# A change to a kernel

A Trainium2 kernel in Tile. Each change is traced through the code before it is run; then its result is given, and at the end why.

## The inputs

From the reference program:

~~~python
D_MODEL = 1024
BATCH = 1
SEQ = 2048
DEPTH = 1
DEC_BATCH = 8
DEC_SEQ = 4
PAST_LEN = 16384
PAGE_SIZE = 128
HGRN_HEADS = 8
HGRN_DK = 128
HGRN_DV = 128
HGRN_FDIM = HGRN_HEADS * HGRN_DK
HGRN_WIDTH = HGRN_HEADS * HGRN_DV
MLSTM_HEADS = 4
MLSTM_DH = 256
MLSTM_WIDTH = MLSTM_HEADS * MLSTM_DH
D_MIX = HGRN_WIDTH + MLSTM_WIDTH
CONV_WIDTH = 4
QKV_BLOCK = 4
CHUNK = 64
EPS = 1e-6
IN_SIZES = (HGRN_FDIM, HGRN_FDIM, HGRN_WIDTH, HGRN_WIDTH, MLSTM_WIDTH, MLSTM_WIDTH, MLSTM_WIDTH, MLSTM_HEADS, MLSTM_HEADS)
W_IN_COLS = sum(IN_SIZES)
SPLIT_IDX = tuple(int(s) for s in np.cumsum(IN_SIZES)[:-1])
FGATE_OFFSET = W_IN_COLS - MLSTM_HEADS
kernel_name = "hymba_hgrn2_mlstm_adaln_step"
F32 = jnp.float32
_first_inputs = setup_inputs
_narrow_inputs = setup_inputs
~~~

The reference program's inputs, by name, type and shape:

~~~text
x_prompt: float32 [1, 2048, 1024]
x_sample: float32 [8, 4, 1024]
c_prompt: float32 [1, 1024]
c_sample: float32 [8, 1024]
state_hgrn: float32 [1, 8, 8, 128, 128]
state_mlstm_C: float32 [1, 8, 4, 256, 256]
state_mlstm_n: float32 [1, 8, 4, 256]
state_mlstm_m: float32 [1, 8, 4]
state_mlstm_conv: float32 [1, 8, 3, 1024]
w_ada: float32 [1, 1024, 3072]
b_ada: float32 [1, 3072]
norm_g: float32 [1, 1024]
w_in: float32 [1, 1024, 7176]
b_in: float32 [1, 7176]
hgrn_lb_logits: float32 [2, 1024]
hgrn_norm_g: float32 [1, 1024]
mlstm_conv_w: float32 [1, 4, 1024]
mlstm_conv_b: float32 [1, 1024]
mlstm_wq: float32 [1, 256, 4, 4]
mlstm_wk: float32 [1, 256, 4, 4]
mlstm_wv: float32 [1, 256, 4, 4]
mlstm_norm_g: float32 [1, 1024]
mlstm_skip: float32 [1, 1024]
w_out: float32 [1, 2048, 1024]
final_g: float32 [1024]
~~~

## The kernel

This version passes the check below. Parts that the changes do not touch are left out, as marked.

~~~python
from collections import deque
from contextlib import ExitStack
import concourse.bass as bass
import concourse.tile as tile
from concourse import mybir
from concourse._compat import with_exitstack
F32 = mybir.dt.float32
F32R = mybir.dt.float32r
I32 = mybir.dt.int32
BF16 = mybir.dt.bfloat16
AF = mybir.ActivationFunctionType
ALU = mybir.AluOpType
PSUM = bass.MemoryType.PSUM
DRAM = bass.MemoryType.DRAM
P = 128
D = 1024
KD = D // P
NPR = 2048
NSEQ = 8
SLEN = 4
NSM = NSEQ * SLEN
SEG = 512
NSEG = NPR // SEG
CH = 128
HC = CH // 2
NCH = SEG // CH
SAMPLED = (2, 1, 0, 3)
HH = 8
HM = 4
DH = 256
EPS = 1e-6
NEG = -1.0e30
LB_MIN = 0.34
XMIN = -43.0
OQ, OF, OI, OZ, OMU, OMZ, OMO, OMI = (1024 * i for i in range(8))
UNITS = {"v": ("v", OI, 0, True), "f": ("f", OF, 0, False), "F": ("f", OF, 1, False), "q": ("q", OQ, 0, False),
         "Q": ("q", OQ, 1, False), "z": ("z", OZ, 0, False), "Z": ("z", OZ, 1, False), "u": ("mu", OMU, 0, False),
         "U": ("mu", OMU, 1, False), "m": ("mz", OMZ, 0, False), "M": ("mz", OMZ, 1, False), "o": ("mo", OMO, 0, True)}
ORDER = (("vfzqFQZuUmMo", "vfqFQzuUZmMo", "vfqFQzuUmMZo", "vfqFQzZuUmMo"),
# ... lines 40 to 42 left out
ACT_SET = "natural_log_exp_and_others"
def bcast_ap(ap, n):
    return bass.AP(tensor=ap.tensor, offset=ap.offset, ap=[[0, n]] + [list(x) for x in ap.ap])
@with_exitstack
def tile_hymba_step(ctx, tc, *args):
    nc = tc.nc
    fl = ctx.enter_context(tc.tile_pool(name="flag", bufs=1))
    flag = fl.tile([1, 1], I32, name="flag")
    hymba_step(tc, flag, False, *args)
    low = nc.values_load(flag[0:1, 0:1], min_val=0, max_val=1)
    with tc.If(low > 0):
        hymba_step(tc, None, True, *args)
@with_exitstack
def hymba_step(ctx, tc, flag, halved, x_prompt, x_sample, c_prompt, c_sample, state_hgrn, state_C, state_n, state_m,
# ... lines 57 to 66 left out
    outc = ctx.enter_context(tc.tile_pool(name="outc", bufs=1))
    dram = ctx.enter_context(tc.tile_pool(name="dram", bufs=1, space=DRAM))
    con = left.enter_context(tc.tile_pool(name="con", bufs=1))
    wk_p = left.enter_context(tc.tile_pool(name="work", bufs=1))
    ring = ctx.enter_context(tc.tile_pool(name="ring", bufs=1, side="right"))
    hpool = right.enter_context(tc.tile_pool(name="hpool", bufs=1, side="right"))
    psr = ctx.enter_context(tc.tile_pool(name="psr", bufs=8, space=PSUM))
    nc.scalar.preload_act_table_set(ACT_SET)
    def act(out, in_, func, bias=0.0, scale=1.0, accum=None):
        kw = {} if accum is None else {"accum_out": accum}
        nc.scalar.activation(out, in_, func, bias=bias, scale=scale, **kw)
    def sigmoid(out, in_, bias=0.0):
        act(out, in_, AF.Exp, scale=-1.0, bias=bias)
        act(out, out, AF.Ln, bias=1.0)
        act(out, out, AF.Exp, scale=-1.0)
    vec, pool, pe, sync = nc.vector, nc.gpsimd, nc.tensor, nc.sync
    def stack_k(t, src, scale=None):
        hi, lo = t[0:NSM], t[NSM:2 * NSM]
        if scale is None:
            vec.tensor_copy(hi, src)
            vec.tensor_tensor(lo, src, hi.bitcast(F32), op=ALU.subtract)
        else:
            vec.tensor_scalar(hi, src, scale, None, op0=ALU.mult)
            vec.scalar_tensor_tensor(lo, src, scale, hi.bitcast(F32), op0=ALU.mult, op1=ALU.subtract)
        act(t[2 * NSM:4 * NSM], t[0:2 * NSM], AF.Copy)
    def stack_v(t, src):
        act(t[0:NSM], src, AF.Copy)
        act(t[NSM:2 * NSM], src, AF.Copy)
        vec.tensor_tensor(t[2 * NSM:3 * NSM], src, t[0:NSM].bitcast(F32), op=ALU.subtract)
        vec.tensor_tensor(t[3 * NSM:4 * NSM], src, t[0:NSM].bitcast(F32), op=ALU.subtract)
    def pscale(out, in_, sc):
        pool.tensor_scalar(out, in_, sc, 0.0, op0=ALU.mult, op1=ALU.add)
    def ps_tile(nm="r"):
        return psr.tile([P, 512], F32, tag="r", name=nm)
    def M(nm, w=SEG + NSM, p=P):
        return wk_p.tile([p, w], F32, tag="M", name=nm, bufs=11)
    def Bt(nm, shape):
        return wk_p.tile(shape, F32, tag="B", name=nm, bufs=9)
    def S2(nm, shape, bufs=6):
        return wk_p.tile(shape, F32, tag="S", name=nm, bufs=bufs)
    def small(nm, shape, bufs=2, dt=F32):
        return wk_p.tile(shape, dt, tag=nm, name=nm, bufs=bufs)
    jp = wk_p.tile([P, P], I32, tag="S", name="jp", bufs=6)
    pool.iota(jp, pattern=[[1, P]], base=0, channel_multiplier=-1)
    ident = outc.tile([P, P], F32, name="ident")
    vec.tensor_scalar(ident, jp, 0.0, None, op0=ALU.is_equal)
    causal = con.tile([P, P], F32, name="causal")
    vec.tensor_scalar(causal, jp, 0.0, None, op0=ALU.is_ge)
    amask = con.tile([P, P], F32, name="amask")
    vec.tensor_scalar(amask, jp, 0.0, NEG, op0=ALU.is_lt, op1=ALU.mult)
    epsc = outc.tile([P, 1], F32, name="epsc")
    vec.memset(epsc, EPS)
    one0 = con.tile([P, 3], F32, name="one0")
    vec.memset(one0, 0.0)
    vec.memset(one0[:, 0:1], 1.0)
    onesm = con.tile([P, P], F32, name="onesm")
    vec.memset(onesm, 1.0 / P)
    def onehot(n, g, nm):
        a = S2(nm + "i", [P, n]).bitcast(I32)
        pool.iota(a, pattern=[[-g, n]], base=0, channel_multiplier=1)
        lo = S2(nm + "l", [P, n])
        hi = con.tile([P, n], F32, name=nm)
        vec.tensor_scalar(lo, a, 0.0, None, op0=ALU.is_ge)
        vec.tensor_scalar(hi, a, float(g - 1), None, op0=ALU.is_le)
        vec.tensor_tensor(hi, hi, lo, op=ALU.mult)
        return hi
    oh4 = onehot(32, 4, "oh4")
    ohx = con.tile([P, NSEQ], F32, name="ohx")
    vec.tensor_reduce(ohx, oh4.rearrange("p (r b) -> p b r", b=NSEQ), axis=mybir.AxisListType.X, op=ALU.add)
    sel = con.tile([P, 3, NSM], F32, name="sel")
    vec.tensor_reduce(sel[:, 2], ident.rearrange("p (g m) -> p m g", m=NSM), axis=mybir.AxisListType.X, op=ALU.add)
    quad = con.tile([P, 2], F32, name="quad")
# ... lines 139 to 144 left out
    causal_s = con.tile([NSM, NSEQ, SLEN], F32, name="causal_s")
    vec.tensor_tensor(causal_s, causal[:NSM, :NSM].rearrange("p (s t) -> p s t", t=SLEN),
                      oh4[:NSM, :NSEQ, None].to_broadcast([NSM, NSEQ, SLEN]), op=ALU.mult)
    amask_s = con.tile([NSM, NSM], F32, name="amask_s")
    vec.tensor_scalar(amask_s, causal_s.rearrange("p s t -> p (s t)"), -1.0, -NEG, op0=ALU.add, op1=ALU.mult)
    def reset_mask(t, step, eng):
        eng.memset(t, 1.0)
        eng.memset(t[:, :SEG].rearrange("p (c t) -> p c t", t=step)[:, :, 0:1], 0.0)
        eng.memset(t[:, SEG:].rearrange("p (c t) -> p c t", t=SLEN)[:, :, 0:1], 0.0)
    hmask = con.tile([P, SEG + NSM], BF16, name="hmask")
# ... lines 155 to 159 left out
    def raw_tile():
        return ring.tile([P, D], F32, tag="raw", name="raw", bufs=2 if halved else 3)
    def load_raw(src, c0):
        t = raw_tile().rearrange("p (k m) -> p k m", k=KD)
        sync.dma_start(t, src[:, c0:c0 + P].rearrange("(k p) m -> p k m", p=P))
        return t
    def split(raw, hi, lo, eng=pool):
        act(hi, raw, AF.Copy)
        eng.tensor_tensor(lo, raw, hi.bitcast(F32), op=ALU.subtract)
    class Unit:
        def __init__(self, c0, wide, src=w_in, kept=None, again=False):
            self.c0, self.wide, self.src, self.kept, self.again = c0, wide, src, kept, again
            self.raw = {}
        def load(self, j):
            if not self.again:
                self.raw[j] = load_raw(self.src, self.c0 + P * j)
        def alloc(self):
            if self.wide:
                self.half = [ring.tile([P, KD // 2, 2, 2 * P], F32R, tag="w8", name="wh8", bufs=4) for _ in range(2)]
                self.parts = [x.rearrange("p k a m -> p (k a m)") for x in self.half]
            else:
                t = ring.tile([P, 2, KD, P], F32R, tag="w8", name="w8", bufs=4)
                self.hi, self.lo = t[:, 0], t[:, 1]
                self.parts = [t.rearrange("p a k m -> p (a k m)")]
        def both(self, k):
            return self.half[k // 4][:, k % 4]
        def keep(self):
            if self.kept is not None and not self.again:
                for i, x in enumerate(self.parts):
                    sync.dma_start(self.kept[i], x.bitcast(F32))
        def split(self, j, eng):
            if self.again:
                sync.dma_start(self.parts[j].bitcast(F32), self.kept[j])
                return
            c = slice(P * j, P * j + P)
            raw, e = self.raw.pop(j), eng if self.src is w_in else vec
            if self.wide:
                for a, t in enumerate(self.half):
                    split(raw[:, 4 * a:4 * a + 4], t[:, :, 0, c], t[:, :, 1, c], e)
            else:
                split(raw, self.hi, self.lo, e)
    cols = con.tile([P, P], F32, name="cols")
# ... lines 202 to 205 left out
    vec.tensor_scalar(acol[:, KD:2 * KD], acol[:, KD:2 * KD], 1.0, None, op0=ALU.add)
    def C(nm, k):
        return cols[:, col[nm] + k:col[nm] + k + 1]
    def C8(nm):
        return cols[:, col[nm]:col[nm] + 8]
    NB = 1 + NSEQ
# ... lines 212 to 219 left out
    ML = 32 + NB + 1
    scs = con.tile([P, KD, ML], F32R, name="scs")
    def gate_prep():
        vec.tensor_copy(scs[:, :, :32], sct)
        vec.tensor_tensor(scs[:, :, 32:], sct[:, :, :NB + 1], scs[:, :, :NB + 1].bitcast(F32), op=ALU.subtract)
# ... lines 225 to 227 left out
    row_loads = []
    def load_rows(src, n, nm):
        nonlocal off
        row_loads.append((rows[off:off + n, :P], src))
        col[nm] = off
        off += n
# ... lines 234 to 246 left out
    lbw = con.tile([P, 6, KD], F32, name="lbw")
    lb, oml, noml = (con.tile([P, KD], F32, name=n) for n in ("lb", "oml", "noml"))
    def cols_prep():
        pt = ps_tile()
        pe.transpose(pt[:, :P], rows[:, :P], ident)
        vec.tensor_copy(cols, pt[:, :P])
# ... lines 253 to 267 left out
    def flag_prep():
        pt = ps_tile()
        pe.transpose(pt[:1, :P], lbw[:, 5, 0:1], ident)
        vec.tensor_reduce(lbw[0:1, 5, 1:2], pt[:1, :P], axis=mybir.AxisListType.X, op=ALU.min)
        vec.tensor_scalar(flag, lbw[0:1, 5, 1:2], LB_MIN, None, op0=ALU.is_lt)
        yield
    bdw = con.tile([P, 3, KD, 4], F32, name="bdw")
    def bd_fill(dst, n, k, eng):
        eng.tensor_tensor(dst.rearrange("p (g j) -> p g j", j=4), bdw[:, n, k, None, :].to_broadcast([P, 32, 4]),
                          oh4[:, :, None].to_broadcast([P, 32, 4]), op=ALU.mult)
    bdd = dram.tile([P, KD, 2, P], F32, name="bdd")
    gw = M("gw", KD * 36).rearrange("p (k m) -> p k m", k=KD)
    gst = con.tile([P, KD, 100], F32R, name="gst")
    vec.memset(gw, 0.0)
    gb = con.tile([36, 1], F32, name="gb")
# ... lines 283 to 286 left out
    W_T = SEG + NSM
    hhi = hpool.tile([P, KD, W_T + NSM], F32R, name="hhi")
    hlo = hpool.tile([P, KD, W_T + NSM], F32R, name="hlo")
    msh = con.tile([P, KD, 1 + NSEQ], F32, name="msh")
    msc = con.tile([P, KD, 1 + NSEQ], F32, name="msc")
    grow = dram.tile([1 + NSEQ, D], F32, name="grow")
    def x_tiles(s):
        res = [(x_prompt[0, s * SEG + c * CH:s * SEG + (c + 1) * CH], c * CH, CH) for c in range(NCH)]
        if s == 0:
            res.append((x_sample.rearrange("b t d -> (b t) d"), SEG, NSM))
        return res
    def x_load(s, c):
        src, t0, n = x_tiles(s)[c]
        xt = Bt("xt", [P, D])
        sync.dma_start(xt[:n], src)
        return xt, t0, n
    rstd = [con.tile([P, NCH + 1], F32, name=f"rstd{i}") for i in range(2)]
    def x_square(s, c, xt, n):
        ss = small("xss", [P, 2], 4)
        for g in range(2):
            junk = ps_tile("junk")
            act(junk[:n], xt[:n, 512 * g:512 * g + 512], AF.Square, accum=ss[:n, g:g + 1])
        vec.tensor_tensor(rstd[s % 2][:n, c:c + 1], ss[:n, 0:1], ss[:n, 1:2], op=ALU.add)
    def x_rstd(s, c=None, n=P):
        r = rstd[s % 2][:n, :NCH] if c is None else rstd[s % 2][:n, c:c + 1]
        act(r, r, AF.Ln, scale=1.0 / D, bias=epsc[:r.shape[0]])
        act(r, r, AF.Exp, scale=-0.5)
    def x_stats(s):
        for c in range(NCH):
            xt, t0, n = x_load(s, c)
            yield
            yield
            x_square(s, c, xt, n)
            yield
        x_rstd(s)
    def x_scale(s, c, xt, n):
        pscale(xt[:n], xt[:n], rstd[s % 2][:n, c:c + 1])
    def x_transpose(xt, n, g):
        ps = ps_tile("pxt")
        for q in range(4):
            k = 4 * g + q
            pe.transpose(ps[:, q * CH:q * CH + n], xt[:n, k * P:k * P + P], ident[:n, :n])
        return ps.rearrange("p (q t) -> p q t", q=4)[:, :, :n]
    def x_modulate(xt, t0, n, pss=None, eng=pool, mid=None):
        sts = []
        for g in range(2):
            ps = pss[g] if pss else x_transpose(xt, n, g)
            st = S2("hst", [P, 4, CH])
            for q in range(4):
                k = 4 * g + q
                if n == CH:
                    if g:
                        act(st[:, q], ps[:, q], AF.Identity, scale=msc[:, k, 0:1], bias=msh[:, k, 0:1])
                    else:
                        vec.tensor_scalar(st[:, q], ps[:, q], msc[:, k, 0:1], msh[:, k, 0:1],
                                          op0=ALU.mult, op1=ALU.add)
                else:
                    v = st[:, q, :n].rearrange("p (b t) -> p b t", t=SLEN)
                    vec.tensor_tensor(v, ps[:, q].rearrange("p (b t) -> p b t", t=SLEN),
                                      msc[:, k, 1:, None].to_broadcast([P, NSEQ, SLEN]), op=ALU.mult)
                    vec.tensor_tensor(v, v, msh[:, k, 1:, None].to_broadcast([P, NSEQ, SLEN]), op=ALU.add)
            sts.append((st[:, :, :n], slice(4 * g, 4 * g + 4)))
        if mid:
            mid()
        t = slice(t0, t0 + n)
        for g, (st, ks) in enumerate(sts):
            if g or eng is None:
                act(hhi[:, ks, t], st, AF.Copy)
            else:
                eng.tensor_copy(hhi[:, ks, t], st)
        for st, ks in sts:
            vec.tensor_tensor(hlo[:, ks, t], st, hhi[:, ks, t].bitcast(F32), op=ALU.subtract)
            if n < CH:
                vec.tensor_tensor(hhi[:, ks, W_T:], st, hhi[:, ks, t].bitcast(F32), op=ALU.subtract)
    def sampled(s, i):
        return i == SAMPLED[s]
    def width(smp):
        return W_T if smp else SEG
    def blocks(smp):
        return [(0, W_T // 2), (W_T // 2, W_T // 2)] if smp else [(0, SEG)]
    def toks(smp):
        return [(c, c * CH, CH) for c in range(NCH)] + ([(NCH, SEG, NSM)] if smp else [])
    def fill(junk, n):
        for _ in range(n):
            pe.matmul(junk[:, :P], ident, ident)
    def ada_load(k):
        t = ring.tile([P, 2 * D], F32, tag="w8", name="wada", bufs=4)
        sync.dma_start(t, w_ada[k * P:k * P + P, :2 * D])
        return t
    def ada_rows(step):
        junk, acc = ps_tile("fill"), ps_tile("pada")
        fill(junk, 10)
        w = {k: ada_load(k) for k in range(4)}
        for k in range(KD):
            step(k)
            t = w.pop(k)
            for q in range(4):
                pe.matmul(acc[32 * q:32 * q + 32], sct[:, k], t[:, 512 * q:512 * q + 512], start=(k == 0),
                          stop=(k == KD - 1), skip_group_check=True)
            fill(junk, 5 if k < KD - 1 else 3)
            if k + 4 < KD:
                w[k + 4] = ada_load(k + 4)
        return acc
    def ada_shift_scale(acc):
        r = Bt("arows", [P, 512])
        vec.tensor_copy(r, acc)
        ps = ps_tile("padt")
        for c in range(4):
            pe.transpose(ps[:, c * P:c * P + P], r[:, c * P:c * P + P], ident)
        v = ps.rearrange("p (c q b) -> p q c b", c=4, q=4)
        for x, dst in ((0, msh), (1, msc)):
            vec.tensor_tensor(dst.rearrange("p (g c) b -> p g c b", g=2), v[:, 2 * x:2 * x + 2, :, :NB],
                              acol[:, x * KD:x * KD + KD].rearrange("p (g c) -> p g c", g=2)[:, :, :, None]
                              .to_broadcast([P, 2, 4, NB]), op=ALU.add)
        vec.tensor_tensor(msc, msc, C8("norm_g")[:, :, None].to_broadcast([P, KD, NB]), op=ALU.mult)
    def ada_gate(g, u):
        Q = 2 * P
# ... lines 404 to 415 left out
    if halved:
        same = {n: onehot(P // n, n, f"same{n}") for n in (64, 32, 16, 8, 4, 2)}
        hE, hqE = (con.tile([P, SEG + NSM], F32, name=n) for n in ("hE", "hqE"))
    sdr = dram.tile([HH, P, P], F32, name="sdr")
    cdr = dram.tile([HM, P, 2, DH + 2], F32, name="cdr")
    def state():
        return small("Sc", [P, P], 3)
    def state_load(s, h):
        if not s:
            return None
        t = state()
        sync.dma_start(t, sdr[h])
        return t
    mcar = con.tile([HM, 1], F32, name="mcar")
    vec.memset(mcar, 0.0)
    mutail = con.tile([P, KD, 3], F32, name="mutail")
    vec.memset(mutail, 0.0)
    ctail = con.tile([P, KD, 3 + 3 * NSEQ], F32, name="ctail")
    nst = con.tile([P, NSEQ, HM, 2], F32, name="nst")
    chist = con.tile([P, KD, 3 * NSEQ], F32, name="chist")
    atm = [con.tile([P, NCH, CH], F32, name=f"atm{i}") for i in range(2)]
    for a in atm:
        vec.memset(a, 0.0)
    atms = [con.tile([NSM, NSM], F32, name=f"atms{i}") for i in range(2)]
    for a in atms:
        vec.memset(a, 0.0)
    ydr = [dram.tile([2 * D, SEG], F32, name=f"ydr{s}") for s in range(NSEG)]
    yds = dram.tile([2 * D, NSM], F32, name="yds")
    rdr = [dram.tile([HM, width(s == 0)], F32, name=f"rdr{s}") for s in range(NSEG)]
    zcs = con.tile([NSM, 4, HM], F32, name="zcs")
    zq = con.tile([P, 2, HM], F32, name="zq")
    decs = con.tile([P, HM, NSEQ], F32, name="decs")
    ddr = [dram.tile([HM, NCH + NSEQ], F32, name=f"ddr{s}") for s in range(NSEG)]
    def proj_ct(smp, u, evac):
        for b, (t0, n) in enumerate(blocks(smp)):
            ps = ps_tile("pct")
            i = 0
            for k in range(KD):
                for w, h in ((u.hi, hhi), (u.lo, hhi), (u.hi, hlo)):
                    pe.matmul(ps[:, :n], w[:, k, :], h[:, k, t0:t0 + n], start=(i == 0), stop=(i == 3 * KD - 1))
                    i += 1
                if k == 3 and len(blocks(smp)) == 1:
                    yield
            evac(ps, t0, n)
            yield
# ... lines 461 to 492 left out
    def drain(g=None):
        while rec and (g is None or g in rec):
            pump()
    def store(dst, src):
        stores.append((1, lambda: sync.dma_start(dst, src)))
    def v_masked(v4, vc):
        vx = wk_p.tile([P, NSEQ, P], F32R, tag="B", name="vexp", bufs=9)
        pool.tensor_tensor(vx, v4[:, None, vc].bitcast(F32).to_broadcast([P, NSEQ, P]),
                           ohx[:, :, None].to_broadcast([P, NSEQ, P]), op=ALU.mult)
        return vx
    def hgrn(s, h, d):
        smp = sampled(s, h // 2)
        W = width(smp)
# ... lines 506 to 508 left out
        S = state_load(s, h)
        tn, hq, (v, v4), vc = d["tn"], d["hq"], d["v"], d["vc"]
        G = M("G")
# ... lines 512 to 515 left out
        def decays():
            vec.tensor_tensor_scan(G[:, :W], hmask[:, :W], G[:, :W], 0.0, op0=ALU.mult, op1=ALU.add)
            vec.tensor_copy(mid, g4[:, :, 0, CH // 2 - 1:CH // 2])
            vec.tensor_tensor(g4[:, :, 0], g4[:, :, 0], mid.to_broadcast([P, NCH, CH // 2]), op=ALU.subtract)
            pool.tensor_scalar(tn[:, :W], tn[:, :W], noml[:, h:h + 1], oml[:, h:h + 1], op0=ALU.mult, op1=ALU.add)
# ... lines 521 to 532 left out
        def scaled():
            vec.tensor_tensor(beta[:, :NCH - 1], sm[:, 0:NCH - 1], sm[:, NCH + 1:2 * NCH], op=ALU.mult)
            vec.tensor_tensor(Ep[:, :W], hq[:, :W], Ep[:, :W], op=ALU.mult)
            vec.tensor_tensor(tn[:, :W], tn[:, :W], G[:, :W], op=ALU.mult)
# ... lines 537 to 570 left out
        R = [None] * NCH
        if not first:
            R[0] = small("R", [P, P], 4)
            pscale(R[0], S, sm[:, NCH:NCH + 1])
        for c in range(NCH):
            pc = pp[:, c * CH:c * CH + CH]
# ... lines 577 to 590 left out
        for c in range(NCH):
            t = slice(c * CH, c * CH + CH)
            pe.matmul(po[:, t], at[:, c], v[:, c, vc], start=True, stop=R[c] is None)
            if R[c] is not None:
                pe.matmul(po[:, t], qt[:, t], R[c], start=False, stop=True)
        ops = None
        if smp:
            ops = hgrn_sample(sq, v4[:, vc], as4)
            for g in range(2):
# ... lines 600 to 602 left out
                vec.tensor_tensor(sv, sv, pu.rearrange("p (s v) -> p s v", s=4), op=ALU.add)
            pool.tensor_tensor(S0, S0, sm[:, 2 * NCH:, None].to_broadcast([P, NSEQ, P]), op=ALU.mult)
            store(hgrn_s[0, :, h].rearrange("b k v -> k b v"), S0)
        yield from hgrn_out(s, h, po, ops)
    def hgrn_queries(S0, q):
        pq = ps_tile("pqs")
        for b in range(NSEQ):
            pe.matmul(pq[NSM * (b % 4):NSM * (b % 4) + NSM, P * (b // 4):P * (b // 4) + P], q[:, SEG:SEG + NSM], S0[:, b],
                      skip_group_check=True)
        sq = small("sqq", [P, 2, P], 1)
        act(sq, pq[:, :2 * P].rearrange("p (a v) -> p a v", a=2), AF.Copy)
        return sq
    def hgrn_sample(sq, v, a):
        pos = ps_tile("pos")
        pe.matmul(pos[:, :NSM], v, a, start=True, stop=False, skip_group_check=True)
        for g in range(2):
            pe.matmul(pos[:, :NSM], sq[:, g], sel[:, g], start=False, stop=(g == 1), skip_group_check=True)
        ops = small("ops", [P, NSM])
        act(ops, pos[:, :NSM], AF.Copy)
        return ops
    def halves(t, w):
        x = t.rearrange("p (b t) -> p b t", t=w)
        return x, x[:, :, w // 2 - 1:w // 2].to_broadcast(list(x.shape))
    def hgrn_halved(s, h, d):
        smp = sampled(s, h // 2)
        W = width(smp)
# ... lines 629 to 631 left out
        S = state_load(s, h)
        tn, hq, (v, v4), vc = d["tn"], d["hq"], d["v"], d["vc"]
        G = M("G")
# ... lines 635 to 640 left out
        for w in (128, 64, 32, 16, 8, 4, 2, 1):
            e = W if w <= SLEN else SEG
            if w > 1:
                x, ref = halves(G[:, :e], w)
                E = hE[:, :e].rearrange("p (b t) -> p b t", t=w)
                vec.tensor_tensor(E, x, ref, op=ALU.subtract)
                vec.scalar_tensor_tensor(hE[:, :e], hE[:, :e], -1.0, hE[:, :e], op0=ALU.mult, op1=ALU.min)
                act(hE[:, :e], hE[:, :e], AF.Exp)
# ... lines 649 to 657 left out
            for c in range(NCH):
# ... lines 659 to 663 left out
                else:
                    vec.copy_predicated(at[:, c].rearrange("p (g t) -> p g t", t=w),
                                        same[w].bitcast(I32)[:, :, None].to_broadcast([P, P // w, w]),
                                        pa[:, t].rearrange("p (g t) -> p g t", t=w))
            if smp and w <= SLEN:
                pss = ps_tile("pss")
                pe.matmul(pss[:NSM, :NSM], kw[:, SEG:], qw[:, SEG:])
# ... lines 671 to 688 left out
        for t0, n, w, o in ((0, SEG, CH, 0),) + (((SEG, NSM, SLEN, 2 * NCH),) if smp else ()):
# ... lines 690 to 692 left out
            vec.tensor_tensor(kd[:, t0:t0 + n].rearrange("p (b t) -> p b t", t=w),
                              end.to_broadcast([P, n // w, w]), x, op=ALU.subtract)
        act(kd[:, :W], kd[:, :W], AF.Exp)
        vec.tensor_tensor(kd[:, :W], tn[:, :W], kd[:, :W], op=ALU.mult)
# ... lines 697 to 714 left out
        R = [None] * NCH
# ... lines 716 to 730 left out
        for c in range(NCH):
            t = slice(c * CH, c * CH + CH)
            pe.matmul(po[:, t], at[:, c], v[:, c, vc], start=True, stop=R[c] is None)
            if R[c] is not None:
                pe.matmul(po[:, t], qg[:, t], R[c], start=False, stop=True)
        ops = None
# ... lines 737 to 746 left out
    def hgrn_out(s, h, po, ops):
        smp = ops is not None
        W = width(smp)
        on = M("on")
# ... lines 751 to 764 left out
        yield
        while ("z", h) not in hd:
            yield
        sz = hd.pop(("z", h))
# ... lines 769 to 778 left out
        def finish():
            vec.tensor_tensor(sz[:, :W], sz[:, :W], y[:, :W], op=ALU.mult)
            vec.scalar_tensor_tensor(y[:, :SEG], pn, C("hg", h), sz[:, :SEG], op0=ALU.mult, op1=ALU.mult)
            if smp:
                vec.scalar_tensor_tensor(ops, ops, C("hg", h), sq, op0=ALU.mult, op1=ALU.mult)
                vec.tensor_tensor(y[:, SEG:W], ops, sz[:, SEG:W], op=ALU.mult)
            y_store(s, h, y, W)
# ... lines 786 to 788 left out
    def y_store(s, k, y, W):
        r = slice(k * P, k * P + P)
        store(ydr[s][r, :], y[:, :SEG])
        if W > SEG:
            store(yds[r, :], y[:, SEG:W])
    def gates(s):
        smp = s == 0
        W = width(smp)
        g = {}
        iy, xf, lf, mmask = M("gi"), M("gf"), M("glf"), M("gmask")
        reset_mask(mmask[:HM], CH, pool)
        for t0, n in blocks(smp):
            ps = ps_tile("pg")
# ... lines 802 to 813 left out
        yield
        vec.scalar_tensor_tensor(l4, x4, 0.0, l4, op0=ALU.min, op1=ALU.subtract)
        b = xf
        b4 = b[:HM, :W]
# ... lines 818 to 846 left out
        Z = M("gZ")
        pool.memset(Z, 0.0)
        m4 = mt[:HM, :W]
        vec.tensor_tensor(Z[0:4, :W], i4, b4, op=ALU.subtract)
        vec.tensor_scalar(Z[96:100, :W], m4, -1.0, None, op0=ALU.mult)
        vec.tensor_tensor(m4, b4, m4, op=ALU.subtract)
        r = mt
        yield
# ... lines 855 to 894 left out
        if smp:
# ... lines 896 to 900 left out
            vec.tensor_copy(decs, dec[:, :, NCH:])
        gd[s] = (zc, dec)
        yield
    gd = {}
    def conv(s, i, j, d):
        smp = sampled(s, i)
        W = width(smp)
# ... lines 908 to 935 left out
    def mlstm_prep(s, i, d):
        smp = sampled(s, i)
        W = width(smp)
        mu, xc = d["mu"], d["xc"]
        bm = small("bm", [P, 2, 2, P], 1)
        sync.dma_start(bm, bdd[:, 2 * i:2 * i + 2])
        zc, dec = gd[s]
        d["Cc"] = small("Cc", [P, 2, DH + 2], 1)
        if s:
# ... lines 945 to 951 left out
        vx = d["vx"] = [wk_p.tile([P, NCH, DH + 2], F32R, tag="B", name=f"vx{a}", bufs=9) for a in range(2)]
        for a in range(2):
            vec.tensor_copy(vx[a][:, :, DH:], one0[:, None, a:a + 2].to_broadcast([P, NCH, 2]))
        for c2 in range(0, NCH, 2):
# ... lines 956 to 961 left out
            act(hi, ps.rearrange("p (c v) -> p c v", c=2), AF.Copy)
            vec.tensor_tensor(lo, ps.rearrange("p (c v) -> p c v", c=2), hi.bitcast(F32), op=ALU.subtract)
        if smp:
            ps = ps_tile("pv")
# ... lines 966 to 979 left out
        dv = dm[:, :SEG].rearrange("p (c t) -> p c t", t=CH)
        pool.tensor_tensor(dv, dv, amask[:, None, :].to_broadcast([P, NCH, CH]), op=ALU.add)
        for c in range(NCH):
            act(dm[:, c * CH:c * CH + CH], dm[:, c * CH:c * CH + CH], AF.Exp, bias=zc[:, c, 0, i:i + 1])
# ... lines 984 to 987 left out
    def mlstm(s, i, d):
        last, smp = s == NSEG - 1, sampled(s, i)
        W = width(smp)
        while s not in gd:
            yield
        zc, dec = gd[s]
        yield from mlstm_prep(s, i, d)
        xc, vx, q, dm, Cc = d["xc"], d["vx"], d["q"], d["dm"], d["Cc"]
        num = Bt("num", [P, NCH, DH + 1])
        first = s == 0
        def head(c):
# ... lines 999 to 1007 left out
            vec.tensor_tensor(dm[:, t], ps[:, :CH], dm[:, t], op=ALU.mult)
            carry = not (first and c == 0)
            ch = small("Ch", [P, 2, 2, DH + 2], 1, F32R) if carry else None
            if carry:
# ... lines 1012 to 1014 left out
            vec.scalar_tensor_tensor(xw[:, 1], ps[:, CH:CH + 2 * P], wc, xw[:, 0].bitcast(F32), op0=ALU.mult,
                                     op1=ALU.subtract)
            if carry:
                vec.tensor_tensor(ch[:, 1], Cc, ch[:, 0].bitcast(F32), op=ALU.subtract)
            vec.tensor_tensor(st[:, 1], dm[:, t], st[:, 0].bitcast(F32), op=ALU.subtract)
            if not carry:
                return st, xw, None, None
            qs = small("qs", [P, 2, 2, CH], 2, F32R)
            act(qs[:, 0], q[:, :, t], AF.Copy)
            vec.tensor_tensor(qs[:, 1], q[:, :, t], qs[:, 0].bitcast(F32), op=ALU.subtract)
            return st, xw, qs, ch
        def mm3(out, a, b, c):
            for q, (x, y) in enumerate(((0, 0), (1, 0), (0, 1))):
                pe.matmul(out[:, :DH + 2], a[:, x], b[y][:, c], start=(q == 0), stop=(q == 2))
# ... lines 1029 to 1031 left out
        for c in range(NCH):
# ... lines 1033 to 1035 left out
            mm3(p1, st, vx, c)
            inter = not (first and c == 0)
            if inter:
                p2 = ps_tile("p2")
                for j in range(2):
                    for n, (x, y) in enumerate(((0, 0), (1, 0), (0, 1))):
                        pe.matmul(p2[:, :DH + 2], qs[:, x, j], ch[:, y, j], start=(j == 0 and n == 0),
                                  stop=(j == 1 and n == 2))
            pcs = []
            for j in range(2):
# ... lines 1046 to 1069 left out
        else:
            store(cdr[i], Cc)
        while "tho" not in d:
            yield
        while "szm_ready" not in d:
            yield
        yield from mlstm_out(s, i, d, num, nums)
# ... lines 1077 to 1086 left out
        def cs_load(b):
            if 4 <= b < first:
                cs = raw_tile().rearrange("p (j v) -> p j v", j=2)[:, :, :DH + 1]
            else:
                cs = S2("cs", [P, 2, DH + 1])
            cst[b] = cs
            sync.dma_start(cs[:, :, :DH], state_C[0, b, i].rearrange("(j p) v -> p j v", p=P))
            vec.tensor_copy(cs[:, :, DH], nst[:, b, i])
        def cs_store(b):
            cs = cst.pop(b)
            sync.dma_start(C_s[0, b, i].rearrange("(j p) v -> p j v", p=P), cs[:, :, :DH])
        def kx_make(b):
            kx = small("kx", [P, DH], 2, F32R)
            vec.tensor_scalar(kx, ks.bitcast(F32), ohx[:, b:b + 1], None, op0=ALU.mult)
            return kx
# ... lines 1102 to 1160 left out
    def mlstm_final_state(i, Cc):
        bd = S2("bdf", [P, 2, P])
        for j in range(2):
            bd_fill(bd[:, j], 1, 2 * i + j, pool)
        yield
        co = S2("co", [P, 2, DH + 1])
# ... lines 1167 to 1173 left out
    def mlstm_out(s, i, d, num, nums):
        last, smp = s == NSEG - 1, sampled(s, i)
        W = width(smp)
        zc, _ = gd[s]
        xc, szm, (tho, ths) = d["xc"], d["szm"], d["tho"]
        sets = [(num, P, NCH, tho, zc[:, :NCH, 3, i])]
        if smp:
            sets.append((nums, NSM, 1, ths[:NSM, None, :], zcs[:, 3, i:i + 1]))
        for nm, n, nch, og, floor in sets:
            f = small("fin", [P, 4, NCH], 3)
            den, rh, ss, kap = (f[:n, a, :nch] for a in range(4))
            dcol = nm[:n, :, DH]
            vec.scalar_tensor_tensor(den, dcol, -1.0, dcol, op0=ALU.mult, op1=ALU.max)
            vec.tensor_tensor(den, den, floor, op=ALU.max)
            vec.reciprocal(rh, den)
            g = nm[:n, :, :DH]
            vec.tensor_tensor(g, og, g, op=ALU.mult)
            junk = small("st", [P, DH], 2)
            for c in range(nch):
                act(junk[:n], nm[:n, c, :DH], AF.Square, scale=f[:n, 1, c:c + 1], accum=f[:n, 2, c:c + 1])
            act(ss, ss, AF.Ln, scale=1.0 / DH, bias=epsc[:n])
            act(ss, ss, AF.Exp, scale=-0.5)
            def scale(nm=nm, n=n, nch=nch, f=f):
                vec.tensor_tensor(f[:n, 3, :nch], f[:n, 2, :nch], f[:n, 1, :nch], op=ALU.mult)
                for c in range(nch):
                    pscale(nm[:n, c, :DH], nm[:n, c, :DH], f[:n, 3, c:c + 1])
            late.append(scale)
        yield
        yield
        yield
        for j in range(2):
            k = 2 * i + j
            parts = []
            ph = ps_tile("ph")
            for c in range(NCH):
                pe.transpose(ph[:, c * CH:c * CH + CH], num[:, c, j * P:j * P + P], ident)
            parts.append((ph, 0, SEG))
            if smp:
                ph = ps_tile("ph")
                pe.transpose(ph[:, :NSM], nums[:, 0, j * P:j * P + P], ident[:NSM, :NSM])
                parts.append((ph, SEG, NSM))
            xs = M("xs")
            e = M("e")
            sigmoid(e[:, :W], szm[:, j, :W])
            pscale(xs[:, :W], xc[:, j, :W], C("sk", k))
            def finish(j=j, k=k, parts=parts, xs=xs, e=e):
                for p_, t0, n in parts:
                    vec.scalar_tensor_tensor(xs[:, t0:t0 + n], p_[:, :n], C("mg", k), xs[:, t0:t0 + n],
                                             op0=ALU.mult, op1=ALU.add)
                vec.tensor_tensor(szm[:, j, :W], szm[:, j, :W], e[:, :W], op=ALU.mult)
                vec.tensor_tensor(xs[:, :W], xs[:, :W], szm[:, j, :W], op=ALU.mult)
                y_store(s, KD + k, xs, W)
# ... lines 1226 to 1228 left out
    def group_units(i, order):
        for a in order:
            kind, o, j, wide = UNITS[a]
            n = i if wide else 2 * i + j
            yield kind, n, o + (2 * n if wide else n) * P, wide
    kept = {}
    def keep_for(c0, wide):
        if c0 not in kept:
            kept[c0] = [dram.tile([P, 2 * D], F32, name=f"wdr{c0}_{i}") for i in range(2 if wide else 1)]
        return kept[c0]
# ... lines 1239 to 1251 left out
    def bias_load(u):
        while u < len(units) and units[u][1] not in ("v", "mo"):
            u += 1
        if u < len(units):
            c0 = (OI if units[u][1] == "v" else OMO) + 2 * units[u][2] * P
            bias[u] = small("bb", [P, 2 * P], 1)
            sync.dma_start(bias[u], bcast_ap(b_in[0, c0:c0 + 2 * P], P))
    KO = 2 * D // P
    KA, NH = 4, 3
    class OutUnit:
        wide = False
        def __init__(self, k):
            self.k = k
        def load(self, j):
            self.raw = raw_tile()
            sync.dma_start(self.raw, w_out[self.k * P:self.k * P + P, :])
        def alloc(self):
            t = ring.tile([P, 2, D], F32R, tag="w8", name="wo8", bufs=4)
            self.hi, self.lo = t[:, 0], t[:, 1]
        def split(self, j, eng):
            split(self.raw, self.hi, self.lo, eng)
    units += [(NSEG, "out", k, OutUnit(k)) for k in range(KA)]
    nload = [0]
# ... lines 1275 to 1278 left out
    def cost(u):
        return 2 if units[u][3].wide else 1
    def stream(u, n=1, eng=pool):
        while n and npiece[0] < len(pieces):
            v, j = pieces[npiece[0]]
            if sum(cost(x) for x in range(u, v + 1)) > 4:
                break
            load_pieces(npiece[0])
            unit = units[v][3]
            if j == 0:
                unit.alloc()
            unit.split(j, eng)
            npiece[0] += 1
            n -= 1
        load_pieces(npiece[0] + 1)
    def load_pieces(p):
        while nload[0] <= min(p, len(pieces) - 1):
            v, j = pieces[nload[0]]
            units[v][3].load(j)
            nload[0] += 1
    def stream_unit(u, eng=pool):
        while npiece[0] < len(pieces) and pieces[npiece[0]][0] <= u:
            stream(u, eng=eng)
    hd = {}
    md = {}
    def ct_evac(t, fn, bias, scale):
        def evac(ps, t0, w):
            act(t[:, t0:t0 + w], ps[:, :w], fn, bias=bias, scale=scale)
        return evac
    def ct_bias(t, bias):
        def evac(ps, t0, w):
            vec.tensor_scalar(t[:, t0:t0 + w], ps[:, :w], bias, XMIN, op0=ALU.add, op1=ALU.max)
        return evac
    def run_unit(u, steps=1, after=None):
        s, kind, n, unit = units[u]
        smp = kind != "gate" and sampled(s, n if kind in ("v", "mo") else n // 2)
        if kind == "f":
            t = M("tn")
# ... lines 1317 to 1336 left out
            def evac(ps, t0, w):
                e = min(t0 + w, SEG)
                act(t[:, j, 3 + t0:3 + e], ps[:, :e - t0], AF.Identity, bias=C("bmu", n))
                if t0 + w > SEG:
                    act(t[:, j, 3 + SEG:].rearrange("p (q t) -> p q t", t=3 + SLEN)[:, :, 3:],
                        ps[:, e - t0:w].rearrange("p (q t) -> p q t", t=SLEN), AF.Identity, bias=C("bmu", n))
# ... lines 1343 to 1349 left out
            def evac(ps, c, w):
                if c < NCH:
                    vec.tensor_tensor(t[:, c], ps[:, :2 * P], bb, op=ALU.add)
                    vec.tensor_tensor(t[:, c], t[:, c], ps[:, 2 * P:], op=ALU.add)
                else:
                    vec.tensor_tensor(ts[:NSM], ps[:NSM, :2 * P], bb[:NSM], op=ALU.add)
                    vec.tensor_tensor(ts[:NSM], ts[:NSM], ps[NSM:2 * NSM, :2 * P], op=ALU.add)
# ... lines 1357 to 1359 left out
        for k_, _ in enumerate(g):
            stream(u)
            if after is not None:
                after(k_)
            pump(steps)
# ... lines 1365 to 1371 left out
        elif kind == "v":
            hd["v", n] = t, None
            if ts is not None:
                v4 = small("v4", [P, 2 * P], 1, F32R)
                stack_v(v4, ts[:NSM])
                hd["v", n] = t, v4
        elif kind == "z":
            hd["z", n] = t
        elif kind == "mu" and n % 2 == 0:
            rec.append(conv(s, n // 2, 0, md[s, n // 2]))
        elif kind == "mu" and n % 2 == 1:
            i = n // 2
            if mrec[0] is not None:
                drain(mrec[0])
            mrec[0] = mlstm(s, i, md[s, i])
            rec.append(mrec[0])
        elif kind == "mz" and n % 2 == 1:
            md[s, n // 2]["szm_ready"] = True
        elif kind == "mo":
            rec.append(mo_sigmoid(s, n, t, ts))
    def mo_sigmoid(s, n, t, ts):
        for m in [t[:, 0:2], t[:, 2:4]] + ([ts[:NSM]] if ts is not None else []):
            vec.tensor_scalar(m, m, XMIN, None, op0=ALU.max)
            sigmoid(m, m)
            yield
        md.setdefault((s, n), {})["tho"] = (t, ts)
    mrec = [None]
    def bd_prep():
        act(gst[:, :, :36], gw, AF.Copy)
        act(gst[:, :, 36:64], gw[:, :, 4:32], AF.Copy)
        vec.tensor_tensor(gst[:, :, 64:], gw, gst[:, :, :36].bitcast(F32), op=ALU.subtract)
        vec.tensor_scalar(bdw[:, 1], bdw[:, 1], DH ** -0.5, None, op0=ALU.mult)
        bt = {}
        for k in range(KD + 2):
            if k >= 2:
                ps = ps_tile("pb")
                pe.matmul(ps[:, :P], bt[k - 2][:, 2], bt[k - 2][:, 3])
                if k % 4 == 2:
                    bo = Bt("bo", [P, 4, 2, P])
                bd_fill(bo[:, (k - 2) % 4, 0], 2, k - 2, pool)
                vec.tensor_copy(bo[:, (k - 2) % 4, 1], ps[:, :P])
                if k % 4 == 1:
                    store(bdd[:, k - 5:k - 1], bo)
            if 1 <= k <= KD:
                t = bt[k - 1]
                ps = ps_tile("pb")
                pe.transpose(ps[:, :P], t[:, 0], ident)
                pe.transpose(ps[:, P:2 * P], t[:, 1], ident)
                vec.tensor_copy(t[:, 2:4], ps[:, :2 * P].rearrange("p (a b) -> p a b", a=2))
            if k < KD:
                t = bt[k] = S2("bt", [P, 4, P])
                bd_fill(t[:, 0], 0, k, pool)
                bd_fill(t[:, 1], 1, k, pool)
            yield
            yield
            yield
    x0 = []
    def x_norm(c):
        x_square(0, c, x0[c][0], x0[c][2])
        x_rstd(0, c)
        x_scale(0, c, x0[c][0], x0[c][2])
    pre = []
    def ada_step(k):
        if k < 4:
            for d in row_loads[4 * k:4 * k + 4]:
                sync.dma_start(*d)
        if k == 2:
            x_norm(0)
        if k == 3:
            gate_prep()
        if k == 4:
            pre.extend(x_transpose(x0[0][0], CH, g) for g in range(2))
        if k == KD - 1:
            cols_prep()
    x0.append(x_load(0, 0))
    acc = ada_rows(ada_step)
    assert len(row_loads) <= 16
    load_pieces(1)
    for c in range(1, NCH):
        x0.append(x_load(0, c))
    ada_shift_scale(acc)
    class Lazy:
        def tensor_tensor(self, *a, **k):
            late.append(lambda: vec.tensor_tensor(*a, **k))
    def flush():
        while late:
            late.popleft()()
    stream(0, 2, eng=Lazy())
    fill(ps_tile("fill"), 10)
    x_modulate(*x0[0], pss=pre, eng=None, mid=flush)
    x_norm(1)
    x_modulate(*x0[1], eng=None)
    x_norm(2)
    x_norm(3)
    def after_first(k_):
        if k_ < 2:
            x_modulate(*x0[k_ + 2], eng=None)
    def sample_prep():
        xt, t0, n = x_load(0, NCH)
        ct = Bt("ct", [P, D])
        sync.dma_start(ct[:3 * NSEQ], state_conv[0].rearrange("b r d -> (b r) d"))
        nt = M("nt")
        sync.dma_start(nt[:2 * HM * NSEQ, :P], state_n[0].rearrange("b h (j p) -> (b h j) p", p=P))
        yield
        yield
        x_square(0, NCH, xt, n)
        yield
        x_rstd(0, NCH, NSM)
        x_scale(0, NCH, xt, n)
        yield
        yield
        yield
        x_modulate(xt, t0, n)
        yield
        ps = ps_tile("pch")
        for k in range(KD):
            pe.transpose(ps[:, k * 3 * NSEQ:(k + 1) * 3 * NSEQ], ct[:3 * NSEQ, k * P:k * P + P],
# ... lines 1489 to 1494 left out
    def final_rows():
        while len(md) < HM * NSEG or "q" not in md[NSEG - 1, HM - 1] or not any("sampled" in md[NSEG - 1, i] for i in range(HM)):
            yield
        ps = ps_tile("pns")
# ... lines 1499 to 1515 left out
    def y_head_load(i):
        s, t0, n = tiles[i]
        yh[i] = M("yr", KA * CH).rearrange("p (k t) -> p k t", k=KA)
        sync.dma_start(yh[i], ydr[s][:KA * P, t0:t0 + n].rearrange("(k p) t -> p k t", p=P))
    def y_head_split(i):
        r = yh[i]
        y = yh[i] = wk_p.tile([P, KA, 2 * CH], F32R, tag="B", name="yh", bufs=9)
        act(y[:, :, :CH], r, AF.Copy)
        vec.tensor_tensor(y[:, :, CH:], r, y[:, :, :CH].bitcast(F32), op=ALU.subtract)
    bias_load(0)
    for s in range(NSEG):
# ... lines 1527 to 1529 left out
        def x_next(c):
            nxt[c] = x_load(s + 1, c)
        def x_now(c):
            x_scale(s + 1, c, nxt[c][0], nxt[c][2])
        def after_last(k_):
            if k_ + 2 < NCH:
                x_next(k_ + 2)
            if k_ < NCH:
                x_modulate(*nxt.pop(k_))
            if k_ + 2 < NCH:
                x_now(k_ + 2)
        for j in range(per):
            u = base + j
            if j == per - 2 and not last:
                x_next(0)
                x_next(1)
            if j == per - 1 and not last:
                x_now(0)
                x_now(1)
            if j == (5 if s == 0 else 1 if last else 2):
                g = gates(s)
                next(g)
                rec.append(g)
            if s == 0 and j == 0:
                for d in const_loads:
                    sync.dma_start(*d)
            if s == 0 and j == 1:
                lb_prep()
                rec.append(bd_prep())
                rec.append(sample_prep())
            if j == 34 and not last:
                rec.append(x_stats(s + 1))
            if last:
# ... lines 1563 to 1567 left out
                if 0 <= o - 1 < NH:
                    y_head_split(o - 1)
            run_unit(u, 1, after_first if u == 0 else after_last if j == per - 1 and not last else None)
    stream_unit(len(units) - 1)
    right.close()
    opa = ctx.enter_context(tc.tile_pool(name="opa", bufs=1, side="right"))
    wo = [(x[3].hi, x[3].lo) for x in units[start[NSEG]:]]
    yt = {}
    def y_load(i):
        s, t0, n = tiles[i]
        yt[i] = []
        for k0, k1 in ((KA if i < NH else 0, KD), (KD, KO)):
            r = raw_tile().rearrange("p (k t) -> p k t", k=KD)[:, :k1 - k0, :n]
            src = ydr[s][k0 * P:k1 * P, t0:t0 + n] if n == CH else yds[k0 * P:k1 * P, :]
            sync.dma_start(r, src.rearrange("(k p) t -> p k t", p=P))
            yt[i].append((k0, k1, r))
    def y_split(i):
        n = tiles[i][2]
        y = opa.tile([P, KO, 2 * CH], F32R, tag="y", name="y", bufs=2)
        for k0, k1, r in yt[i]:
            act(y[:, k0:k1, :n], r, AF.Copy)
            vec.tensor_tensor(y[:, k0:k1, n:2 * n], r, y[:, k0:k1, :n].bitcast(F32), op=ALU.subtract)
        yt[i] = y
    def x_out(i):
        s, t0, n = tiles[i]
        xt = op.tile([P, D], F32, tag="xo", name="xo", bufs=2)
        if n == CH:
            sync.dma_start(xt, x_prompt[0, s * SEG + t0:s * SEG + t0 + CH])
        else:
            sync.dma_start(xt[:n], x_sample.rearrange("b t d -> (b t) d"))
        return xt
    def out_mm(i, k, acc, gs=(0, 1)):
        n = tiles[i][2]
        wh, wl = wo[k]
        y = (yh if i < NH and k < KA else yt)[i]
        hi, lo, both = y[:, k, :n], y[:, k, n:2 * n], y[:, k, :2 * n]
        mm = ((hi, wh), (lo, wh), (hi, wl)) if n == CH else ((both, wh), (both, wl))
        for g in gs:
            for q, (a, b) in enumerate(mm):
                pe.matmul(acc[g][:n if n == CH else 2 * n], a, b[:, 512 * g:512 * g + 512],
                          start=(k == 0 and q == 0), stop=(k == KO - 1 and q == len(mm) - 1))
    def out_acc():
        return [ps_tile("pout"), ps_tile("pout")]
# ... lines 1611 to 1615 left out
            out_mm(i, k, accs[i])
            pump()
        if i == 0:
            y_split(0)
            y_load(1)
    y_split(1)
    def wo_load(k):
        r = raw_tile()
        sync.dma_start(r, w_out[k * P:k * P + P, :])
        return r
    raws = {k: wo_load(k) for k in range(KA, KA + 2)}
    drain()
    while stores:
        stores.popleft()[1]()
    left.close()
    op = ctx.enter_context(tc.tile_pool(name="op", bufs=1))
    op.tile([P, 8], F32, name="oppad")
    for k in range(KA, KO):
        if k + 2 < KO:
            raws[k + 2] = wo_load(k + 2)
        h = op.tile([P, D], F32R, name=f"wh{k}")
        l = op.tile([P, D], F32R, name=f"wl{k}")
        r = raws.pop(k)
        act(h, r, AF.Copy)
        (pool if k % 3 == 2 else vec).tensor_tensor(l, r, h.bitcast(F32), op=ALU.subtract)
        wo.append((h, l))
        out_mm(0, k, accs[0])
        if k < 2 * KA:
            out_mm(1, k, accs[1])
        elif k >= 3 * KA:
            out_mm(1, k - KA, accs[1])
        if k == KO - 2:
            y_load(2)
    fg = op.tile([P, D], F32, name="fg")
    sync.dma_start(fg, bcast_ap(final_g, P))
    gt = op.tile([P, D], F32, name="gate")
    sync.dma_start(gt, bcast_ap(grow[0], P))
    for k in range(KO - KA, KO):
        out_mm(1, k, accs[1])
    y_split(2)
    done = None
    for i, (s, t0, n) in enumerate(tiles):
        if n == CH:
            dst = y_prompt[0, s * SEG + t0:s * SEG + t0 + CH]
        else:
            dst = y_sample.rearrange("b t d -> (b t) d")
            for b in range(NSEQ):
                sync.dma_start(gt[b * SLEN:(b + 1) * SLEN], bcast_ap(grow[1 + b], SLEN))
        if 2 <= i < len(tiles) - 1:
            y_load(i + 1)
            y_split(i + 1)
        xt = x_out(i)
        if done is not None:
            sync.dma_start(*done)
        if i < 2:
# ... lines 1671 to 1680 left out
        o = op.tile([P, D], F32, tag="oo", name="oo", bufs=2)
        ss = op.tile([P, 4], F32, tag="oss", name="oss", bufs=2)
# ... lines 1683 to 1698 left out
_INS = ['x_prompt', 'x_sample', 'c_prompt', 'c_sample', 'state_hgrn', 'state_mlstm_C', 'state_mlstm_n',
# ... lines 1700 to 1702 left out
_OUTS = [((1, 2048, 1024), 'float32'), ((8, 4, 1024), 'float32'), ((1, 1, 8, 128, 128), 'float32'),
# ... lines 1704 to 1706 left out
def kernel(**inputs):
# ... lines 1708 to 1714 left out
    for name in _INS:
        a = _np.ascontiguousarray(inputs[name])
        arrays[f"in_{name}_dram"] = a
        args.append(nc.dram_tensor(f"in_{name}_dram", a.shape, _mybir.dt.from_np(a.dtype), kind="ExternalInput").ap())
    for i, (shape, dtype) in enumerate(_OUTS):
        dt = _mybir.dt.from_np(_np.dtype(dtype))
        args.append(nc.dram_tensor(f"out_{i}_dram", shape, dt, kind="ExternalOutput").ap())
# ... lines 1722 to 1726 left out
~~~

## The check

Each version is built for the chip and then run in the instruction-level simulator with its race detector on. The run must end, and the outputs must be finite and agree with the reference within bounds. A version can fail by a data race, a semaphore race, a deadlock, NaN or inf, wrong values, a read of memory that it has not written, or a refusal by the build. The simulator fills memory that was never written with NaN and refuses most reads of bytes that still belong to an earlier tile. Tile gives a tile its slot at its first write; tiles of one tag take their slots in the order in which the code first writes them, while other ready work may be reordered; a deadlock over slots is found when the kernel is built.

## Change 1, to the kernel above

~~~diff
--- before.py
+++ after.py
@@ -1196,7 +1196,10 @@
             def scale(nm=nm, n=n, nch=nch, f=f):
                 vec.tensor_tensor(f[:n, 3, :nch], f[:n, 2, :nch], f[:n, 1, :nch], op=ALU.mult)
                 for c in range(nch):
-                    pscale(nm[:n, c, :DH], nm[:n, c, :DH], f[:n, 3, c:c + 1])
+                    if c % 2:
+                        pscale(nm[:n, c, :DH], nm[:n, c, :DH], f[:n, 3, c:c + 1])
+                    else:
+                        vec.tensor_scalar(nm[:n, c, :DH], nm[:n, c, :DH], f[:n, 3, c:c + 1], None, op0=ALU.mult)
             late.append(scale)
         yield
         yield
@@ -1403,6 +1406,8 @@
         vec.tensor_scalar(bdw[:, 1], bdw[:, 1], DH ** -0.5, None, op0=ALU.mult)
         bt = {}
         for k in range(KD + 2):
+            while k == 6 and 0 not in gd:
+                yield
             if k >= 2:
                 ps = ps_tile("pb")
                 pe.matmul(ps[:, :P], bt[k - 2][:, 2], bt[k - 2][:, 3])
@@ -1637,7 +1642,7 @@
         l = op.tile([P, D], F32R, name=f"wl{k}")
         r = raws.pop(k)
         act(h, r, AF.Copy)
-        (pool if k % 3 == 2 else vec).tensor_tensor(l, r, h.bitcast(F32), op=ALU.subtract)
+        vec.tensor_tensor(l, r, h.bitcast(F32), op=ALU.subtract)
         wo.append((h, l))
         out_mm(0, k, accs[0])
         if k < 2 * KA:
~~~

### Trace

1. The hunks, in order.
 - `scale` in `mlstm_out`: even `c` moves from `pscale` (GpSimd) to `vec.tensor_scalar`; it touches `num` (tag "B"), `nums` and `fin`.
 - `bd_prep`: at `k == 6` the generator yields until key 0 is in `gd`; it touches `bt` (tag "S", 6 slots), `bo` (tag "B"), a "r" PSUM tile and DRAM `bdd`.
 - Output projection: the low part `l` is always made on Vector; before, `k` = 5, 8, 11, 14 went to GpSimd.

2. Hunk 1, legality and values. The old call computes `in*sc + 0.0`; the new one `in*sc` with `None, op0=ALU.mult`, the form `kx_make` also uses with a [P,1] scalar. For `num`, n=128 and nch=4: c=0 and 2 on Vector, c=1 and 3 on GpSimd. For `nums`, n=32 and nch=1: only c=0, on Vector. All operands are F32 in SBUF and start at partition 0, so no quadrant differs. Output and input are the same access pattern. The Trainium skill's VectorE page warns of partial overlap in the two-port mode; an exact in-place operand has no element written by one port before the other has to read it.

3. Hunk 1, order. The scalar `f[:n, 3, c:c+1]` is written by the line above in the same closure, `vec.tensor_tensor(f[:n, 3, :nch], ...)`. That page says a Vector read right after a Vector write of a [P,1] operand is stale without a semaphore. Are these synchronised? Both are Tile instructions on tracked tiles, so the read-after-write dependency is recorded and gets its wait. The Square activations read `nm` earlier and the transposes read it later; these are tracked likewise. Default-argument binding keeps `nm, n, nch, f` per set. This closes.

4. Hunk 2, what is held at the pause. By hand:
 - k=0: `bt[0]` filled.
 - k=1: `bt[0]` transposed, `bt[1]` filled.
 - k=2: matmul on `bt[0]`, new `bo` filled at index 0.
 - k=5: index 3 of `bo` filled, `k % 4 == 1` holds, so `store(bdd[:, 0:4], bo)`; `bt[4]` transposed; `bt[5]` filled.
 - k=6: pause, before `ps_tile("pb")` and before the new `bo` (`k % 4 == 2`).
 So no PSUM tile and no half-filled `bo` is held over the pause. Only `bt[4]` and `bt[5]` await a later reader.

5. Can the two held "S" slots deadlock the six? A seventh "S" tile live at once with six others, `bt[4]` and `bt[5]` among them, and coded before the k=6 matmul, would need a slot whose last reader comes later. Even if the two `hst` of `sample_prep`'s `x_modulate` fell in the pause, the printed allocations would make 2 + 2 = 4. The `onehot` tiles are written at setup. `cs` tiles belong to sampled head i=2 of segment 0, whose `mlstm` begins with `while s not in gd`, hence after the pause condition clears. `bdf` and `co` serve final state. Any "S" use inside the left-out parts of `gates`, `conv` or `hgrn` is not visible. No printed line reaches seven.

6. Can the pause never end? `gd[s] = (zc, dec)` is set near the end of `gates(0)`. It is appended at j=5 for s=0, after `bd_prep` at j=1. Does `gates` need what `bd_prep` makes late? `gst` is made in `bd_prep`'s first lines, before the loop; `bdd` is loaded in the printed `mlstm_prep`, not visibly in `gates`. So there is no printed cycle. `pump` is left out; `mlstm` already yields on the same `gd` condition and `hgrn_out` yields on `hd`, so waiting generators are an established form.

7. Is `bdd` written before it is loaded? `mlstm_prep` loads `bdd[:, 2*i:2*i+2]`. Heads 0 and 1 use blocks 0–3, whose store is queued at k=5, before the pause. Heads 2 and 3 use blocks 4–7, queued at k=9. From the resume, k=6 to k=9 cross three groups of three yields, nine pumps of this generator. `mlstm(0,0)` also waits on `gd`, and before `mlstm(0,2)` is created, `drain(mrec[0])` must run `mlstm(0,1)` to its end, through four chunks and the output; the generator is pumped beside it if `pump` rotates. The pop of `stores` is in an unseen line, so exact distance cannot be counted. The margin looks wide.

8. Hunk 3. `vec.tensor_tensor(l, r, h.bitcast(F32), op=ALU.subtract)` ran on Vector for k=4, 6, 7, ... with the same tiles. `h` is written by `act` first, `r` by `wo_load`; `l` has its own name `wl{k}`, so no slot is reused. `raws` still rotates through the same raw slots: k+2 loads before k is popped, with the reader now on another engine and tracked. Values are the same subtraction.

9. Weighing. The arithmetic is unchanged in all three hunks. The riskiest access is the load of `bdd[:, 4:6]` by `mlstm_prep(0, 2)` after the delayed store; it is closed by `drain(mrec[0])` ahead of that head, and the slot question by the pause falling after the complete `bo` and holding two of six "S" tiles. The remaining doubt is the unseen `pump` and unseen "S" uses, which would show as a deadlock or an unwritten read. The forecast is a pass.

Verdict before the run: it passes the check (chance of passing: 83 in 100).

### Result

The version passed the check. It also gave the right result on a Trainium2 chip.

## Why change 1 passed

A near version produced NaN or inf:

~~~text
NonfiniteError: bdd_153 has 65536 nan elements, 100%
~~~

From that version to this one:

~~~diff
--- before.py
+++ after.py
@@ -1407,5 +1407,5 @@
         bt = {}
         for k in range(KD + 2):
-            while k == 4 and 0 not in gd:
+            while k == 6 and 0 not in gd:
                 yield
             if k >= 2:
@@ -1441,13 +1441,11 @@
             for d in row_loads[4 * k:4 * k + 4]:
                 sync.dma_start(*d)
-        if k == 0:
-            x0.append(x_load(0, 1))
-        if k in (2, 4):
-            x_norm(k // 2 - 1)
+        if k == 2:
+            x_norm(0)
         if k == 3:
             gate_prep()
         if k == 4:
             pre.extend(x_transpose(x0[0][0], CH, g) for g in range(2))
-        if k == 5:
+        if k == KD - 1:
             cols_prep()
     x0.append(x_load(0, 0))
@@ -1455,5 +1453,5 @@
     assert len(row_loads) <= 16
     load_pieces(1)
-    for c in range(2, NCH):
+    for c in range(1, NCH):
         x0.append(x_load(0, c))
     ada_shift_scale(acc)
@@ -1464,10 +1462,10 @@
         while late:
             late.popleft()()
-    stream(0)
-    stream(0, eng=Lazy())
+    stream(0, 2, eng=Lazy())
     fill(ps_tile("fill"), 10)
     x_modulate(*x0[0], pss=pre, eng=None, mid=flush)
+    x_norm(1)
+    x_modulate(*x0[1], eng=None)
     x_norm(2)
-    x_modulate(*x0[1], eng=None)
     x_norm(3)
     def after_first(k_):
~~~

The riskiest access is the load of `bdd` in `mlstm_prep`: `sync.dma_start(bm, bdd[:, 2 * i:2 * i + 2])`. It is right only if the store of those blocks comes earlier in program order, since dependencies follow the order in which the code issues accesses. Both `mlstm` and the paused `bd_prep` wait for key 0 of `gd`, so the pause must fall after the store that heads 0 and 1 need. `while k == 6 and 0 not in gd:` does that. At k=5, `k % 4 == 1` has already queued `store(bdd[:, k - 5:k - 1], bo)`, that is blocks 0 to 3.

With `k == 4`, only blocks 0 and 1 were in `bo`, and no store had been queued. Once `gd` is set, the store still lies three yields away, behind k=4, while `mlstm` goes straight to its load.

The message fits: 128 × 2 × 2 × 128 = 65536 elements is exactly one head's slice, and 100% NaN means that none of it had been written. The reader is likely head 0; the message does not name it.

Blocks 4 to 7 are stored at k=9. `drain(mrec[0])` delays head 2 until head 1 has finished. The rule comes from the code's order and the message. The pop of `stores` that serves these heads is in a left-out line; the only printed one empties the queue after the last `drain()`.

The trace in hindsight. The forecast was right. Step 7 decided it: blocks 0 to 3 are queued at k=5, before the pause. The near version shows what happens when the pause precedes that store. Recounted: k=5 and k=9 store blocks 0 to 3 and 4 to 7, and nine yields lie between the resume and the second store. In step 8, k = 5, 8, 11 and 14 are the iterations that moved.

Step 9 ranks `bdd[:, 4:6]` as riskiest; the near version failed on one whole head's slice, likely the first, which step 7 had also closed. Steps 5, 6 and 7 rested partly on left-out lines (`pump`, other "S" uses, the pop of `stores`). The result settles those doubts for this version: no slot deadlock, an ending pause and stores in time, with the right result on the chip.

To carry over. When a generator that fills a DRAM scratch tile is made to wait on the same condition as its reader, count by hand which stores are queued before the pause and compare them with the slice that the first reader loads.
